# A change to a kernel

A Trainium2 kernel in Tile. Each change is traced through the code before it is run; then its result is given, and at the end why.

## The inputs

From the reference program:

~~~python
D_MODEL = 2048
BATCH = 1
SEQ = 256
DEPTH = 1
GRID_W = 64
MEM_LEN = 256
ATT_HEAD_DIM = 128
ATT_WIDTH = D_MODEL // 2
ATT_HEADS = ATT_WIDTH // ATT_HEAD_DIM
ATT_KV_HEADS = 2
Q_BLOCK = 128
ROPE_THETA = 10000.0
ML_WIDTH = D_MODEL - ATT_WIDTH
ML_HEADS = 4
ML_V_DIM = ML_WIDTH // ML_HEADS
ML_QK_DIM = ML_V_DIM // 2
ML_CHUNK = 64
MIX_WIDTH = ATT_WIDTH + ML_WIDTH
IN_SPLITS = (ATT_WIDTH, ATT_KV_HEADS * ATT_HEAD_DIM, ATT_KV_HEADS * ATT_HEAD_DIM,
             ML_HEADS * ML_QK_DIM, ML_HEADS * ML_QK_DIM, ML_WIDTH, ML_WIDTH,
             2 * ML_HEADS, 2 * ML_HEADS)
IN_TOTAL = sum(IN_SPLITS)
XA_HEADS = 4
XA_HEAD_DIM = D_MODEL // XA_HEADS
PEER_HEADS = 8
PEER_NKEYS = 128
PEER_EXPERTS = PEER_NKEYS * PEER_NKEYS
PEER_TOPK = 16
PEER_QDIM = 256
PEER_BLOCK = 128
ALPHA = (2.0 * DEPTH) ** 0.25
BETA = (8.0 * DEPTH) ** -0.25
LN_EPS = 1e-5
RMS_EPS = 1e-6
kernel_name = "hybrid_attn_mlstm_peer_encoder"
_first_inputs = setup_inputs
~~~

The reference program's inputs, by name, type and shape:

~~~text
x: float32 [1, 256, 2048]
mem: float32 [1, 256, 2048]
w_in: float32 [1, 2048, 4624]
b_igate: float32 [1, 2, 4]
b_fgate: float32 [1, 2, 4]
att_q_norm: float32 [1, 128]
att_k_norm: float32 [1, 128]
ml_norm: float32 [1, 1024]
w_out: float32 [1, 2048, 2048]
ln1_g: float32 [1, 2048]
ln1_b: float32 [1, 2048]
xa_wq: float32 [1, 2048, 2048]
xa_wk: float32 [1, 2048, 2048]
xa_wv: float32 [1, 2048, 2048]
xa_wo: float32 [1, 2048, 2048]
ln2_g: float32 [1, 2048]
ln2_b: float32 [1, 2048]
peer_wq: float32 [1, 2048, 2048]
peer_subkeys: float32 [1, 8, 2, 128, 128]
peer_u: float32 [1, 16384, 2048]
peer_v: float32 [1, 16384, 2048]
ln3_g: float32 [1, 2048]
ln3_b: float32 [1, 2048]
~~~

## The kernel

This version passes the check below. Parts that the changes do not touch are left out, as marked.

~~~python
# ... lines 1 to 4 stand in the diff
from concourse import mybir
from concourse.masks import make_identity
F32 = mybir.dt.float32
F32R = mybir.dt.float32r
U32 = mybir.dt.uint32
AF = mybir.ActivationFunctionType
ALU = mybir.AluOpType
AX = mybir.AxisListType
P = 128
T = 256
NT = 2
D = 2048
KT = D // P
ALPHA = 2.0 ** 0.25
LN_EPS = 1e-5
RMS_EPS = 1e-6
# ... lines 21 to 27 stand in the diff
         dbg=None, nq=NQ):
    nc = tc.nc
    V, S, G, PE = nc.vector, nc.scalar, nc.gpsimd, nc.tensor
    dbg = dbg or {}
    def dump(name, ap):
        if name in dbg:
            nc.sync.dma_start(dbg[name], ap)
    ctx = ExitStack()
    def pool(name, bufs=1, space=None, stack=ctx):
        kw = {"space": space} if space is not None else {}
        return stack.enter_context(tc.tile_pool(name=name, bufs=bufs, **kw))
# ... lines 39 to 48 left out
    dram = pool("dram", 1, bass.MemoryType.DRAM)
    def tp_tile(name):
        return ps_tp.tile([P, 512], F32, name=name, tag="tp")
    def ms_tile(name):
        return ps_ms.tile([P, 512], F32, name=name, tag="ms")
    def pj_tile(name):
        return ps_pj.tile([P, 512], F32, name=name, tag="pj")
    def raw_tile(name):
        return raw_p.tile([P, 2048], F32, name=name, tag="raw")
    ident = cp.tile([P, P], F32, name="ident")
    make_identity(nc, ident)
    iota = cp.tile([P, P], F32, name="iota")
    G.iota(iota, [[1, P]], channel_multiplier=0, allow_small_or_imprecise_dtypes=True)
    eps_c = cp.tile([P, 2], F32, name="eps_c")
    G.memset(eps_c[:, 0:1], RMS_EPS)
    G.memset(eps_c[:, 1:2], LN_EPS)
    def copy_on(eng, dst, src):
        if eng == 0:
            S.copy(dst, src)
        else:
            V.tensor_copy(dst, src)
    def split(hi, lo, src):
        S.copy(hi, src)
        V.tensor_tensor(lo, src, hi.bitcast(F32), ALU.subtract)
    def rsqrt(dst, src, scale, eps_ap, tmp_pool, n, nm):
        v = tmp_pool.tile([P, n], F32, name=f"rsv_{nm}", tag=f"rsv{n}")
        t = tmp_pool.tile([P, n], F32, name=f"rst_{nm}", tag=f"rst{n}")
        V.tensor_scalar(v, src, scale, eps_ap, ALU.mult, ALU.add)
        S.activation(t, v, AF.Ln)
        S.activation(dst, t, AF.Exp, scale=-0.5)
        V.tensor_tensor(t, dst, dst, ALU.mult)
        V.tensor_tensor(t, t, v, ALU.mult)
        V.tensor_scalar(t, t, -0.5, 1.5, ALU.mult, ALU.add)
        V.tensor_tensor(dst, dst, t, ALU.mult)
# ... lines 83 to 85 left out
    def op_chunk(op, src, kg, nm):
        xs = raw_tile(f"{nm}s{kg}")[:, :1024].rearrange("p (k t) -> p k t", k=4)
        nc.sync.dma_start(xs, src[kg])
        hv, lv = op[0][:, kg * 4:kg * 4 + 4, :], op[1][:, kg * 4:kg * 4 + 4, :]
        split(hv, lv, xs)
    def proj_gen(op, w, width, nm, consumer, ps_tile=None, before=None):
        ps = [(ps_tile or pj_tile)(f"{nm}_ps{t}") for t in range(NT)]
        for kg in range(4):
            if before is not None:
                before(kg)
            raw = raw_tile(f"{nm}_r{kg}").rearrange("p (k c) -> p k c", k=4)[:, :, :width]
            nc.sync.dma_start(raw, w[kg])
            for k2 in range(2):
                hi = hi_p.tile([P, 1024], F32R, name=f"{nm}_h{kg}{k2}", tag="hi")
                lo = lo_p.tile([P, 1024], F32R, name=f"{nm}_l{kg}{k2}", tag="lo")
                hv = hi.rearrange("p (k c) -> p k c", k=2)[:, :, :width]
                lv = lo.rearrange("p (k c) -> p k c", k=2)[:, :, :width]
                split(hv, lv, raw[:, 2 * k2:2 * k2 + 2, :])
                for kk in range(2):
                    k = kg * 4 + k2 * 2 + kk
                    st, sp = k == 0, k == KT - 1
                    for t in range(NT):
                        s = slice(t * P, (t + 1) * P)
                        PE.matmul(ps[t][:, :width], op[0][:, k, s], hv[:, kk, :], start=st, stop=False)
                        PE.matmul(ps[t][:, :width], op[1][:, k, s], hv[:, kk, :], start=False, stop=False)
# ... lines 111 to 122 stand in the diff
    opA_p = pool("opA", 1, None, st1)
    st2 = ExitStack()
    ap_ = pool("attn", 1, None, st2)
    ap2 = pool("attn2", 2, None, st2)
    xop = new_op(opA_p, "xT")
    csr = raw_tile("csr")
# ... lines 129 to 132 left out
    nc.scalar.dma_start(grow[:, 0, :], att_q_norm.to_broadcast([P, P]))
    nc.scalar.dma_start(grow[:, 1, :], att_k_norm.to_broadcast([P, P]))
    bgate = ap_.tile([P, 16], F32, name="bgate")
    nc.scalar.dma_start(bgate[:, 0:8], b_igate.rearrange("o a b -> o (a b)").to_broadcast([P, 8]))
    nc.scalar.dma_start(bgate[:, 8:16], b_fgate.rearrange("o a b -> o (a b)").to_broadcast([P, 8]))
    tabc = ap_.tile([P, 2, NT, P], F32, name="tabc")
    tabs = ap_.tile([P, 2, NT, P], F32, name="tabs")
    for w_ in range(2):
        V.tensor_tensor(tabc[:, w_], cs[:, 0], grow[:, w_].unsqueeze(1).to_broadcast([P, NT, P]), ALU.mult)
        for hf in range(2):
            dst = tabs[:, w_].rearrange("p n (g h f) -> p n g h f", g=2, h=2)
            sn = cs[:, 1].rearrange("p n (g h f) -> p n g h f", g=2, h=2)
            gr = grow[:, w_].rearrange("p (g h f) -> p g h f", g=2, h=2)
            for n in range(NT):
                V.tensor_tensor(dst[:, n, :, hf, :], sn[:, n, :, hf, :], gr[:, :, 1 - hf, :], ALU.mult)
# ... lines 148 to 152 left out
    so = ap_.tile([P, NT, 1024], F32, name="so")
    gt = ap_.tile([P, NT, 16], F32, name="gt")
    G.memset(mva[:, :, :, 256:257], 1.0)
    def to_hA(c0):
        def f(ps):
            for t in range(NT):
                copy_on(t, hA[:, t, c0:c0 + 512], ps[t])
        return f
    def softmax_rows(sp, p, nblk, scale, nm):
        mx = ap2x.tile([P, nblk], F32, name=f"mx{nm}", tag=f"mx{nblk}")
        ls = ap2x.tile([P, nblk], F32, name=f"ls{nm}", tag=f"ls{nblk}")
        V.tensor_reduce(mx, sp, AX.X, ALU.max)
        V.tensor_scalar(mx, mx, -scale, None, ALU.mult)
        for j in range(nblk):
            S.activation(p[:, j, :], sp[:, j, :], AF.Exp, bias=mx[:, j:j + 1], scale=scale,
                         accum_out=ls[:, j:j + 1])
        V.reciprocal(ls, ls)
        for j in range(nblk):
            V.tensor_scalar(p[:, j, :], p[:, j, :], ls[:, j:j + 1], None, ALU.mult)
    ap2x = ap2
    def rope():
        ss = ap_.tile([P, NT, 10], F32, name="ss")
        for tt in range(NT):
            for h in range(10):
# ... lines 177 to 182 stand in the diff
        for tt in range(NT):
            for h0, nh, w_ in ((8, 2, 1), (0, 4, 0), (4, 4, 0)):
                qv = hA[:, tt, h0 * P:(h0 + nh) * P].rearrange("p (h f) -> p h f", h=nh)
                V.tensor_tensor(qv, qv, rs[:, tt, h0:h0 + nh].unsqueeze(2).to_broadcast([P, nh, P]), ALU.mult)
                t1 = ap2.tile([P, 4, P], F32, name=f"rt1_{tt}{h0}", tag="rt1", bufs=1)[:, :nh]
                t2 = ap2.tile([P, 4, P], F32, name=f"rt2_{tt}{h0}", tag="rt2")[:, :nh]
                q6 = qv.rearrange("p h (g a f) -> p h g a f", g=2, a=2)
                t6 = t2.rearrange("p h (g a f) -> p h g a f", g=2, a=2)
                s6 = tabs[:, w_, tt].rearrange("p (g a f) -> p g a f", g=2, a=2)
                for g_ in range(2):
                    for hf in range(2):
                        G.tensor_tensor(t6[:, :, g_, hf, :], q6[:, :, g_, 1 - hf, :],
# ... lines 195 to 200 stand in the diff
            tp = tp_tile(nm)
            for j in range(2):
                for tt in range(NT):
                    PE.transpose(tp[:, j * T + tt * P:j * T + (tt + 1) * P],
# ... lines 205 to 215 stand in the diff
                for j in range(2):
                    PE.matmul(sp[:, j * T:(j + 1) * T], qT[:, j, tt * P:(tt + 1) * P], kT[:, kv, :],
                              start=True, stop=True)
# ... lines 219 to 224 stand in the diff
                for sc in range(2):
                    for tt in range(NT):
                        PE.transpose(tp[:, sc * T + tt * P:sc * T + (tt + 1) * P],
                                     pts[tt][:, j, sc * P:(sc + 1) * P], ident)
                pT = ap2.tile([P, 2, T], F32, name=f"gpT{hp}{j}", tag="pT")
                copy_on(j, pT.rearrange("p a b -> p (a b)"), tp)
# ... lines 231 to 236 stand in the diff
    def mgates():
        V.tensor_tensor(gt, gt, bgate.unsqueeze(1).to_broadcast([P, NT, 16]), ALU.add)
        az = ap_.tile([P, NT, 8], F32, name="az")
        zf = gt[:, :, 8:16]
        S.activation(az, zf, AF.Abs)
        S.activation(az, az, AF.Exp, scale=-1.0)
        S.activation(az, az, AF.Ln, bias=1.0)
        V.scalar_tensor_tensor(zf, zf, 0.0, az, ALU.min, ALU.subtract)
        rows = raw_tile("gate_rows")
        li, lf, b = (rows[:4, i * 512:(i + 1) * 512].rearrange("p (a b) -> p a b", a=2) for i in range(3))
        zz = rows[:4, 1536:1536 + T]
        for dst, c0 in ((li, 0), (lf, 8)):
            tp = tp_tile(f"gtp{c0}")
            for d in range(2):
                for tt in range(NT):
                    PE.transpose(tp[:4, d * T + tt * P:d * T + (tt + 1) * P],
                                 gt[:, tt, c0 + 4 * d:c0 + 4 * d + 4], ident)
            V.tensor_copy(dst.rearrange("p a b -> p (a b)"), tp[:4, :])
# ... lines 255 to 260 stand in the diff
            V.tensor_tensor_scan(dr(b, d), dr(lf, d), zz, 0.0, ALU.add, ALU.add)
        V.tensor_tensor(li, li, b, ALU.subtract)
        for d in range(2):
            V.tensor_tensor_scan(dr(nM, d), dr(li, d), dr(li, d), 0.0, ALU.max, ALU.max)
# ... lines 265 to 270 stand in the diff
            for d in range(2):
                for tt in range(NT):
                    o = ((q * 2 + d) * NT + tt) * 4
                    PE.transpose(tp[:, o:o + 4], src[:, d, tt * P:(tt + 1) * P], ident[:4, :4])
        V.tensor_copy(col.rearrange("p a b c d -> p (a b c d)"), tp[:, :32])
        sel = ap_.tile([4, 4, P], F32, name="sel")
        V.tensor_copy(sel, ident[:4, :4].unsqueeze(2).to_broadcast([4, 4, P]))
        msk = ap_.tile([P, 2, P], F32, name="msk")
        G.memset(msk, 0.0)
        G.affine_select(msk[:, 0, :], msk[:, 0, :], pattern=[[1, P]], compare_op=ALU.is_ge, fill=NEG,
                        base=0, channel_multiplier=-1)
        G.affine_select(msk[:, 1, :], msk[:, 1, :], pattern=[[-1, P]], compare_op=ALU.is_ge, fill=NEG,
                        base=0, channel_multiplier=1)
# ... lines 284 to 289 stand in the diff
        tp = tp_tile(f"mqkp{h}")
        for tt in range(NT):
            PE.transpose(tp[:, tt * P:(tt + 1) * P], hA[:, tt, 1536 + h * P:1536 + (h + 1) * P], ident)
            PE.transpose(tp[:, T + tt * P:T + (tt + 1) * P], mk[:, tt, h * P:(h + 1) * P], ident)
        S.copy(qkT.rearrange("p a b -> p (a b)"), tp)
        sT = ms_tile(f"msT{h}")
        for st in range(2):
            PE.matmul(sT[:, st * T:(st + 1) * T], qkT[:, 1, st * P:(st + 1) * P], qkT[:, 0, :],
# ... lines 298 to 303 stand in the diff
            PE.matmul(bc[:, :T], sel[:, h, :], nM[:, d, :], start=True, stop=True)
            dd = ap2.tile([P, 3, P], F32, name=f"mD{h}{d}", tag="mD")
            V.tensor_tensor(dd[:, 0:2, :], bc[:, :T].rearrange("p (a b) -> p a b", a=2),
                            msk[:, d, :].unsqueeze(1).to_broadcast([P, 2, P]), ALU.add)
            for st in range(2):
                S.activation(dd[:, st, :], dd[:, st, :], AF.Exp, bias=col[:, 0, d, st, h:h + 1])
            so_, to_ = (0, 1) if d == 0 else (1, 0)
            S.activation(dd[:, 2, :], bc[:, to_ * P:(to_ + 1) * P], AF.Exp, bias=col[:, 0, d, so_, h:h + 1])
            for st in range(2):
# ... lines 313 to 318 stand in the diff
                o = ms_tile(f"mo{h}{tt}{d}")
                off = (d == 0 and tt == 1) or (d == 1 and tt == 0)
                PE.matmul(o[:, :257], W[d][:, tt, :], mva[:, tt, h, :], start=True, stop=not off)
                if off:
                    PE.matmul(o[:, :257], W[d][:, 2, :], mva[:, 1 - tt, h, :], start=False, stop=True)
                r = ap2.tile([P, 1], F32, name=f"mr{h}{tt}{d}", tag=f"mr{d}")
                V.tensor_tensor(r, o[:, 256:257], col[:, 1, d, tt, h:h + 1], ALU.max)
                V.scalar_tensor_tensor(r, o[:, 256:257], -1.0, r, ALU.mult, ALU.max)
                V.reciprocal(r, r)
                hv = hm[:, tt, h * 256:(h + 1) * 256]
                if d == 0:
                    S.activation(hv, o[:, :256], AF.Copy, scale=r)
                else:
# ... lines 332 to 337 stand in the diff
        rsqrt(rs.rearrange("p a b -> p (a b)"), mss.rearrange("p a b -> p (a b)"),
              1.0 / 256, eps_c[:, 0:1], ap_, 8, "ml")
        for tt in range(NT):
            for h in range(4):
                c = slice(h * 256, (h + 1) * 256)
                V.scalar_tensor_tensor(hm[:, tt, c], hm[:, tt, c], rs[:, tt, h:h + 1], so[:, tt, c],
                                       ALU.mult, ALU.mult)
        for kp in range(4):
            tp = tp_tile(f"mltp{kp}")
            for j in range(2):
                for tt in range(NT):
                    k = kp * 2 + j
                    PE.transpose(tp[:, j * T + tt * P:j * T + (tt + 1) * P], hm[:, tt, k * P:(k + 1) * P], ident)
            sl = slice(8 + kp * 2, 10 + kp * 2)
            split(mixop[0][:, sl, :], mixop[1][:, sl, :], tp.rearrange("p (a b) -> p a b", a=2))
    mlrow = raw_tile("mlrow")
    def sig(dst, src):
# ... lines 355 to 361 stand in the diff
        for t in range(NT):
            copy_on(t, mk[:, t, :], ps[t])
    def c_mv(h0):
        def f(ps):
            for t in range(NT):
                copy_on(t, mva[:, t, h0:h0 + 2, 0:256], ps[t].rearrange("p (a b) -> p a b", a=2))
        return f
# ... lines 369 to 375 stand in the diff
    def c_mo(c0, w):
        def f(ps):
            for t in range(NT):
# ... lines 379 to 402 stand in the diff
    st2.close()
    st2 = ExitStack()
    cr_ = pool("cross", 1, None, st2)
    cr2 = pool("cross2", 2, None, st2)
    ap2x = cr2
    res = acc_p.tile([P, NT, D], F32, name="res1", tag="acc")
    for tt in range(NT):
        nc.sync.dma_start(res[:, tt, :], x[0, tt * P:(tt + 1) * P, :])
    def add_res(bn, blk):
        def f(ps):
            c = slice(blk * 512, (blk + 1) * 512)
            for t in range(NT):
                V.scalar_tensor_tensor(res[:, t, c], res[:, t, c], ALPHA, ps[t], ALU.mult, ALU.add)
                V.bn_stats(bn[:, t, blk, :], res[:, t, c])
        return f
    def ln_stats(bn, nm, pl):
# ... lines 419 to 424 left out
        V.scalar_tensor_tensor(nb, mv[:, :, 0], -1.0, rs, ALU.mult, ALU.mult)
        return rs, nb, mv
    def ln_to_op(op, bn, li_, nm, pl, pl2):
        rs, nb, mv = ln_stats(bn, nm, pl)
        for blk in range(4):
            c = slice(blk * 512, (blk + 1) * 512)
            S.activation(res[:, 0, c], res[:, 0, c], AF.Identity, bias=nb[:, 0:1], scale=rs[:, 0:1])
            V.tensor_scalar(res[:, 1, c], res[:, 1, c], rs[:, 1:2], nb[:, 1:2], ALU.mult, ALU.add)
            for kp in range(2):
                tp = tp_tile(f"{nm}tp{blk}{kp}")
                tm = pl2.tile([P, 2, T], F32, name=f"{nm}tm{blk}{kp}", tag="lntm")
                k0 = blk * 4 + kp * 2
                for j in range(2):
                    for tt in range(NT):
                        PE.transpose(tp[:, j * T + tt * P:j * T + (tt + 1) * P],
                                     res[:, tt, (k0 + j) * P:(k0 + j + 1) * P], ident)
                for j in range(2):
                    V.tensor_scalar(tm[:, j, :], tp[:, j * T:(j + 1) * T],
                                    lnc[:, 2 * li_, k0 + j:k0 + j + 1], lnc[:, 2 * li_ + 1, k0 + j:k0 + j + 1],
                                    ALU.mult, ALU.add)
                hv, lv = op[0][:, k0:k0 + 2, :], op[1][:, k0:k0 + 2, :]
                S.copy(hv, tm)
                V.tensor_tensor(lv, tm, hv.bitcast(F32), ALU.subtract)
    def ln_res(g_row, b_row, nm):
        gr = raw_tile(f"{nm}g")
        br = raw_tile(f"{nm}b")
        nc.sync.dma_start(gr, g_row.to_broadcast([P, D]))
        nc.sync.dma_start(br, b_row.to_broadcast([P, D]))
        for t in range(NT):
            G.tensor_tensor(res[:, t, :], res[:, t, :], gr, ALU.mult)
            G.tensor_tensor(res[:, t, :], res[:, t, :], br, ALU.add)
    bn1 = cr_.tile([P, NT, 4, 6], F32, name="bn1")
    for blk in range(4):
        proj(mixop, w_out[blk], 512, f"wo{blk}", add_res(bn1, blk))
# ... lines 459 to 461 left out
    for kg in range(4):
        op_chunk(mop, memT, kg, "m")
    ckT = cr_.tile([P, KT, T], F32, name="ckT")
    cv = cr_.tile([P, NT, D], F32, name="cv")
    def block_T(dst, ps, nm):
        kb = cr2.tile([P, NT, 512], F32, name=f"kb{nm}", tag="kb")
        for t in range(NT):
            copy_on(t, kb[:, t, :], ps[t])
        for kp in range(2):
            tp = tp_tile(f"{nm}btp{kp}")
            for j in range(2):
                for tt in range(NT):
                    PE.transpose(tp[:, j * T + tt * P:j * T + (tt + 1) * P],
                                 kb[:, tt, (kp * 2 + j) * P:(kp * 2 + j + 1) * P], ident)
            copy_on(kp, dst[:, kp * 2:kp * 2 + 2, :], tp.rearrange("p (a b) -> p a b", a=2))
    for blk in range(4):
        proj(mop, xa_wk[blk], 512, f"wk{blk}",
             lambda ps, blk=blk: block_T(ckT[:, blk * 4:blk * 4 + 4, :], ps, f"k{blk}"))
    def c_v(blk):
        def f(ps):
            for t in range(NT):
                copy_on(t, cv[:, t, blk * 512:(blk + 1) * 512], ps[t])
        return f
    for blk in range(4):
        proj(mop, xa_wv[blk], 512, f"wv{blk}", c_v(blk))
    ln_res(ln1_g, ln1_b, "l1r")
    oop = new_op(opA_p, "oT")
    def cross_head(h):
        def f(ps):
            qT = cr2.tile([P, 4, T], F32, name=f"cqT{h}", tag="cqT")
            block_T(qT, ps, f"q{h}")
            sp = ms_tile(f"csp{h}")
            for tt in range(NT):
                for k in range(4):
                    PE.matmul(sp[:, tt * T:(tt + 1) * T], qT[:, k, tt * P:(tt + 1) * P], ckT[:, h * 4 + k, :],
# ... lines 497 to 499 left out
            tp = tp_tile(f"cpt{h}")
            for sc in range(2):
                for tt in range(NT):
                    PE.transpose(tp[:, sc * T + tt * P:sc * T + (tt + 1) * P],
                                 p[:, tt, sc * P:(sc + 1) * P], ident)
            pT = cr2.tile([P, 2, T], F32, name=f"cpT{h}", tag="cpT")
            S.copy(pT.rearrange("p a b -> p (a b)"), tp)
            for kp in range(2):
                o = ms_tile(f"co{h}{kp}")
                for j in range(2):
                    c0 = h * 512 + (kp * 2 + j) * P
                    for sc in range(2):
                        PE.matmul(o[:, j * T:(j + 1) * T], cv[:, sc, c0:c0 + P], pT[:, sc, :],
# ... lines 513 to 516 left out
    for h in range(4):
        proj(x1op, xa_wq[h], 512, f"wq{h}", cross_head(h))
    bn2 = cr_.tile([P, NT, 4, 6], F32, name="bn2")
    for blk in range(4):
        proj(oop, xa_wo[blk], 512, f"wx{blk}", add_res(bn2, blk))
    x2op = new_op(opB_p, "x2T")
    ln_to_op(x2op, bn2, 1, "l2", cr_, cr2)
    dump("x2_h", x2op[0].bitcast(F32))
    dump("x2_l", x2op[1].bitcast(F32))
    st2.close()
    st1.close()
# ... lines 528 to 554 stand in the diff
                    for tt in range(NT):
                        PE.transpose(tp[:, j * T + tt * P:j * T + (tt + 1) * P],
                                     qb[:, tt, (kp * 2 + j) * P:(kp * 2 + j + 1) * P], ident)
                copy_on(0, qT[:, kp * 2:kp * 2 + 2, :], tp.rearrange("p (a b) -> p a b", a=2))
            for tt in range(NT):
                sp = ms_tile(f"pss{blk}{tt}")
                for j in range(4):
                    PE.matmul(sp[:, j * P:(j + 1) * P], qT[:, j, tt * P:(tt + 1) * P], skT[:, blk * 4 + j, :],
# ... lines 563 to 574 stand in the diff
        def done(h):
            g = ghp.tile([P, NT, 512], F32, name=f"gh{q}", tag="gh")
# ... lines 577 to 609 stand in the diff
                for j in range(2):
                    ev = eq[:, j * 16:(j + 1) * 16, :]
# ... lines 612 to 654 stand in the diff
    atp = pool("at", 2, None, stV)
    Gt = {}
# ... lines 657 to 663 stand in the diff
        ah = aop.tile([P, 4, T], F32R, name=f"ah{q}", tag="ah")
        al = aop.tile([P, 4, T], F32R, name=f"al{q}", tag="al")
        for b in range(2):
            tp = tp_tile(f"ta{q}_{b}")
            for a in range(2):
                for t in range(NT):
                    PE.transpose(tp[:, a * T + t * P:a * T + (t + 1) * P],
                                 ghs[q][:, t, (2 * b + a) * P:(2 * b + a + 1) * P], ident)
# ... lines 672 to 679 stand in the diff
            V.tensor_tensor(al[:, sl, :], at, ah[:, sl, :].bitcast(F32), ALU.subtract)
# ... lines 681 to 687 stand in the diff
            nc.sync.dma_start(v, peer_v[q, half, ip])
            for ii in range(2):
                a = ip * 2 + ii
                vh = hi_p.tile([P, 1024], F32R, name=f"vh{q}{half}{a}", tag="hi")
                vl = lo_p.tile([P, 1024], F32R, name=f"vl{q}{half}{a}", tag="lo")
                S.copy(vh, v[:, ii, :])
                V.tensor_tensor(vl, v[:, ii, :], vh.bitcast(F32), ALU.subtract)
                st, sp = a == 0, a == 3
                for t in range(NT):
                    s = slice(t * P, (t + 1) * P)
                    for c in range(2):
                        dd = slice(c * 512, (c + 1) * 512)
                        PE.matmul(o[t][c], ah[:, a, s], vh[:, dd], start=st, stop=False)
                        PE.matmul(o[t][c], al[:, a, s], vh[:, dd], start=False, stop=False)
                for t in range(NT):
                    s = slice(t * P, (t + 1) * P)
                    for c in range(2):
                        dd = slice(c * 512, (c + 1) * 512)
                        PE.matmul(o[t][c], ah[:, a, s], vl[:, dd], start=False, stop=sp)
        for t in range(NT):
            for c in range(2):
                dd = slice(half * 1024 + c * 512, half * 1024 + (c + 1) * 512)
                if q == 0:
# ... lines 711 to 716 stand in the diff
        Agen(q)
# ... lines 718 to 726 stand in the diff
    nc.sync.dma_start(gr, ln3_g.to_broadcast([P, D]))
    nc.sync.dma_start(br, ln3_b.to_broadcast([P, D]))
    for blk in range(4):
        c = slice(blk * 512, (blk + 1) * 512)
# ... lines 731 to 737 stand in the diff
    ctx.close()
_OUTS = [((1, 256, 2048), 'float32')]
def _rope_tables():
    import numpy as np
    t = np.arange(256)
    inv = (np.float32(10000.0) ** (-np.arange(32, dtype=np.float32) / np.float32(32))).astype(np.float32)
# ... lines 744 to 748 left out
def _layout(inputs):
    import numpy as np
# ... lines 751 to 755 left out
    r = {"x": a["x"], "xT": cols(a["x"]), "memT": cols(a["mem"]),
         "w_inA": blocks(a["w_in"][0][:, :4096], 512), "w_inB": blocks(a["w_in"][0][:, 4096:], 264)}
    for n in ("b_igate", "b_fgate", "att_q_norm", "att_k_norm", "ml_norm"):
# ... lines 759 to 767 left out
    r["peer_wq"] = blocks(a["peer_wq"][0], 512)
    r["subkeysT"] = a["peer_subkeys"][0].reshape(16, P, P).transpose(2, 0, 1)
    r["peer_uT"] = a["peer_u"][0].reshape(NQ, 512, 4, 4, P).transpose(0, 2, 4, 3, 1)
# ... lines 771 to 775 left out
def kernel(**inputs):
    import numpy as _np
    import concourse.bacc as _bacc
    import concourse.tile as _tile
    from concourse import mybir as _mybir
    from concourse.bass_utils import run_bass_kernel_spmd as _run
    nc = _bacc.Bacc("TRN2", target_bir_lowering=False, num_devices=1)
    arrays, args = {}, []
    for name, a in _layout(inputs).items():
        arrays[f"in_{name}_dram"] = a
        args.append(nc.dram_tensor(f"in_{name}_dram", a.shape, _mybir.dt.from_np(a.dtype), kind="ExternalInput").ap())
    for i, (shape, dtype) in enumerate(_OUTS):
        dt = _mybir.dt.from_np(_np.dtype(dtype))
        args.append(nc.dram_tensor(f"out_{i}_dram", shape, dt, kind="ExternalOutput").ap())
# ... lines 790 to 794 left out
~~~

## The check

Each version is built for the chip and then run in the instruction-level simulator with its race detector on. The run must end, and the outputs must be finite and agree with the reference within bounds. A version can fail by a data race, a semaphore race, a deadlock, NaN or inf, wrong values, a read of memory that it has not written, or a refusal by the build. The simulator fills memory that was never written with NaN and refuses most reads of bytes that still belong to an earlier tile. Tile gives a tile its slot at its first write; tiles of one tag take their slots in the order in which the code first writes them, while other ready work may be reordered; a deadlock over slots is found when the kernel is built.

## Change 1, to the kernel above

~~~diff
--- before.py
+++ after.py
@@ -1,4 +1,5 @@
 import math
+from collections import deque
 from contextlib import ExitStack
 import concourse.bass as bass
 import concourse.tile as tile
@@ -21,7 +22,7 @@
 NEG = -1.0e30
 HEADS = 8
 NQ = 32
-LEAD = 10
+LEAD = 12
 def body(tc, x, xT, memT, w_inA, w_inB, b_igate, b_fgate, att_q_norm, att_k_norm, ml_norm, w_out,
          ln1_g, ln1_b, xa_wq, xa_wk, xa_wv, xa_wo, ln2_g, ln2_b, lncol,
          peer_wq, subkeysT, peer_uT, peer_v, ln3_g, ln3_b, cos_t, sin_t, out,
@@ -111,12 +112,19 @@
                     for t in range(NT):
                         s = slice(t * P, (t + 1) * P)
                         PE.matmul(ps[t][:, :width], op[0][:, k, s], lv[:, kk, :], start=False, stop=sp)
-            if kg == 1:
-                yield
-        consumer(ps)
-    def proj(*a, **k):
+            if kg == 3:
+                consumer(ps)
+            yield
+    side = deque()
+    def step(n):
+        while n > 0 and side:
+            if next(side[0], "end") == "end":
+                side.popleft()
+            else:
+                n -= 1
+    def proj(*a, n=0, **k):
         for _ in proj_gen(*a, **k):
-            pass
+            step(n)
     lnc = cp.tile([P, 4, KT], F32, name="lnc")
     nc.scalar.dma_start(lnc, lncol)
     st1 = ExitStack()
@@ -177,6 +185,7 @@
                 scr = ap2.tile([P, 256], F32, name=f"sq{tt}{h}", tag="sq")
                 S.activation(scr[:, :P], hA[:, tt, h * P:(h + 1) * P], AF.Square,
                              accum_out=ss[:, tt, h:h + 1])
+            yield
         rs = ap_.tile([P, NT, 10], F32, name="rs")
         rsqrt(rs.rearrange("p a b -> p (a b)"), ss.rearrange("p a b -> p (a b)"),
               1.0 / P, eps_c[:, 0:1], ap_, 20, "qk")
@@ -195,6 +204,7 @@
                                         s6[:, g_, hf, :].unsqueeze(1).to_broadcast([P, nh, 32]), ALU.mult)
                 V.tensor_tensor(t1, qv, tabc[:, w_, tt].unsqueeze(1).to_broadcast([P, nh, P]), ALU.mult)
                 V.tensor_tensor(qv, t1, t2, ALU.add)
+                yield
     def gqa():
         kT = ap_.tile([P, 2, T], F32, name="kT")
         def heads_T(dst, h0, nm):
@@ -205,11 +215,13 @@
                                  hA[:, tt, (h0 + j) * P:(h0 + j + 1) * P], ident)
             V.tensor_copy(dst.rearrange("p a b -> p (a b)"), tp)
         heads_T(kT, 8, "kTtp")
+        yield
         scale = P ** -0.5
         for hp in range(4):
             kv = hp // 2
             qT = ap2.tile([P, 2, T], F32, name=f"qT{hp}", tag="qT")
             heads_T(qT, hp * 2, f"qTtp{hp}")
+            yield
             pts = []
             for tt in range(NT):
                 sp = ms_tile(f"gsp{hp}{tt}")
@@ -219,6 +231,7 @@
                 p = ap2.tile([P, 2, T], F32, name=f"gp{hp}{tt}", tag=f"gp{tt}", bufs=1)
                 softmax_rows(sp.rearrange("p (a b) -> p a b", a=2), p, 2, scale, f"g{hp}{tt}")
                 pts.append(p)
+                yield
             o = ms_tile(f"go{hp}")
             for j in range(2):
                 tp = tp_tile(f"gpt{hp}{j}")
@@ -231,6 +244,7 @@
                 for sc in range(2):
                     PE.matmul(o[:, j * T:(j + 1) * T], hA[:, sc, 1280 + kv * P:1280 + (kv + 1) * P],
                               pT[:, sc, :], start=sc == 0, stop=sc == 1)
+                yield
             split(mixop[0][:, hp * 2:hp * 2 + 2, :], mixop[1][:, hp * 2:hp * 2 + 2, :],
                      o.rearrange("p (a b) -> p a b", a=2))
     ml = {}
@@ -255,6 +269,7 @@
         nM = ap_.tile([4, 2, T], F32, name="nM")
         eg = lf
         G.memset(zz, 0.0)
+        yield
         def dr(a, d):
             return a[:, d, :] if d == 0 else a[:, d, ::-1]
         for d in range(2):
@@ -265,6 +280,7 @@
         V.tensor_tensor(eg, b, nM, ALU.add)
         S.activation(eg.rearrange("p a b -> p (a b)"), eg.rearrange("p a b -> p (a b)"), AF.Exp, scale=-1.0)
         V.tensor_scalar(nM, nM, -1.0, None, ALU.mult)
+        yield
         col = ap_.tile([P, 2, 2, NT, 4], F32, name="gcol")
         tp = tp_tile("gcoltp")
         for q, src in ((0, li), (1, eg)):
@@ -284,6 +300,7 @@
         ml.update(nM=nM, col=col, sel=sel, msk=msk)
         mss = ap_.tile([P, NT, 4], F32, name="mss")
         ml.update(hm=hm, mss=mss)
+        yield
     def mlstm(h):
         nM, col, sel, msk, hm, mss = (ml[k] for k in ("nM", "col", "sel", "msk", "hm", "mss"))
         qkT = ap2.tile([P, 2, T], F32, name=f"mqkT{h}", tag="mqkT")
@@ -298,6 +315,7 @@
                       start=True, stop=True)
         sS = ap2.tile([P, 2, T], F32, name=f"msS{h}", tag="msS", bufs=1)
         S.activation(sS.rearrange("p a b -> p (a b)"), sT, AF.Copy, scale=P ** -0.5)
+        yield
         W = []
         for d in range(2):
             bc = tp_tile(f"mbc{h}{d}")
@@ -313,6 +331,7 @@
                 V.tensor_tensor(dd[:, st, :], sS[:, st, st * P:(st + 1) * P], dd[:, st, :], ALU.mult)
             V.tensor_tensor(dd[:, 2, :], sS[:, so_, to_ * P:(to_ + 1) * P], dd[:, 2, :], ALU.mult)
             W.append(dd)
+            yield
         for tt in range(NT):
             ps = []
             for d in range(2):
@@ -332,6 +351,7 @@
                     V.scalar_tensor_tensor(hv, o[:, :256], r, hv, ALU.mult, ALU.add)
             scr = ap2.tile([P, 256], F32, name=f"msq{h}{tt}", tag="sq")
             S.activation(scr, hv, AF.Square, accum_out=mss[:, tt, h:h + 1])
+            yield
     def mlstm_out():
         hm, mss = ml["hm"], ml["mss"]
         rs = ap_.tile([P, NT, 4], F32, name="mrs")
@@ -355,7 +375,7 @@
         S.activation(dst, src, AF.Exp, scale=-1.0)
     def sig2(c):
         for tt in range(NT):
-            G.tensor_scalar(so[:, tt, c], so[:, tt, c], 1.0, None, ALU.add)
+            V.tensor_scalar(so[:, tt, c], so[:, tt, c], 1.0, None, ALU.add)
             V.reciprocal(so[:, tt, c], so[:, tt, c])
             G.tensor_tensor(so[:, tt, c], so[:, tt, c], mlrow[:, c], ALU.mult)
     def c_mk(ps):
@@ -369,7 +389,7 @@
     def c_g(ps):
         for t in range(NT):
             V.tensor_copy(gt[:, t, :], ps[t][:, 248:264])
-        mgates()
+        side.append(mgates())
         for t in range(NT):
             sig(so[:, t, 776:1024], ps[t][:, 0:248])
         sig2(slice(776, 1024))
@@ -379,24 +399,27 @@
                 sig(so[:, t, c0:c0 + w], ps[t][:, :w])
             sig2(slice(c0, c0 + w))
         return f
-    xchunk = lambda kg: op_chunk(xop, xT, kg, "x")
-    proj(xop, w_inA[2], 512, "p2", to_hA(1024), before=xchunk)
-    nc.scalar.dma_start(mlrow[:, :1024], ml_norm.to_broadcast([P, 1024]))
-    proj(xop, w_inA[0], 512, "p0", to_hA(0))
-    proj(xop, w_inA[1], 512, "p1", to_hA(512))
-    rope()
-    proj(xop, w_inB[1], 264, "pg", c_g)
-    gqa()
-    proj(xop, w_inA[3], 512, "p3", to_hA(1536))
-    proj(xop, w_inA[4], 512, "p4", c_mk)
-    proj(xop, w_inA[5], 512, "p5", c_mv(0))
-    mlstm(0)
-    mlstm(1)
-    proj(xop, w_inA[6], 512, "p6", c_mv(2))
-    mlstm(2)
-    mlstm(3)
-    proj(xop, w_inA[7], 512, "p7", c_mo(0, 512))
-    proj(xop, w_inB[0], 264, "p8", c_mo(512, 264))
+    def xchunk(kg):
+        op_chunk(xop, xT, kg, "x")
+        if kg == 3:
+            nc.scalar.dma_start(mlrow[:, :1024], ml_norm.to_broadcast([P, 1024]))
+    proj(xop, w_inB[1], 264, "pg", c_g, before=xchunk)
+    proj(xop, w_inA[2], 512, "p2", to_hA(1024), n=1)
+    proj(xop, w_inA[0], 512, "p0", to_hA(0), n=1)
+    proj(xop, w_inA[1], 512, "p1", to_hA(512), n=1)
+    side.append(rope())
+    side.append(gqa())
+    proj(xop, w_inA[3], 512, "p3", to_hA(1536), n=2)
+    proj(xop, w_inA[4], 512, "p4", c_mk, n=2)
+    proj(xop, w_inA[5], 512, "p5", c_mv(0), n=2)
+    side.append(mlstm(0))
+    side.append(mlstm(1))
+    proj(xop, w_inA[6], 512, "p6", c_mv(2), n=3)
+    side.append(mlstm(2))
+    side.append(mlstm(3))
+    proj(xop, w_inA[7], 512, "p7", c_mo(0, 512), n=4)
+    proj(xop, w_inB[0], 264, "p8", c_mo(512, 264), n=4)
+    step(1000)
     mlstm_out()
     dump("att_h", mixop[0].bitcast(F32))
     dump("att_l", mixop[1].bitcast(F32))
@@ -528,27 +551,35 @@
     stU = ExitStack()
     ghp = pool("gh", min(LEAD, nq), None, stU)
     sm_ = pool("small", 1, None, stU)
-    gd = dram.tile([P, 8, P, 32], F32, name="gate_dram")
+    gd = dram.tile([P, 16, P, 16], F32, name="gate_dram")
     stA = ExitStack()
     ta = pool("topA", 1, None, stA)
     ta2 = pool("topA2", 2, None, stA)
+    toh = pool("toh", 6, None, stA)
     skT = ta.tile([P, 16, P], F32, name="skT")
     nc.sync.dma_start(skT, subkeysT)
-    slT = sm_.tile([P, 3, T], F32, name="slT")
-    tvs = [sm_.tile([P, 16, 16], F32, name=f"tv{t}") for t in range(NT)]
-    tis = [sm_.tile([P, 16, 16], U32, name=f"ti{t}") for t in range(NT)]
+    slT = ta.tile([P, 3, T], F32, name="slT")
+    tvs = [ta.tile([P, 16, 16], F32, name=f"tv{t}") for t in range(NT)]
+    tis = [ta.tile([P, 16, 16], U32, name=f"ti{t}") for t in range(NT)]
     def top16(vals, idx, src, scratch):
         V.max(vals[:, 0:8], src)
         V.max_index(idx[:, 0:8], vals[:, 0:8], src)
         V.match_replace(scratch, vals[:, 0:8], src, -3.0e38)
         V.max(vals[:, 8:16], scratch)
         V.max_index(idx[:, 8:16], vals[:, 8:16], scratch)
+    def topk1(blk, tt, sS):
+        for j in range(4):
+            scr = ta2.tile([P, P], F32, name=f"scr{blk}{tt}{j}", tag="scr")
+            top16(tvs[tt][:, blk * 4 + j, :], tis[tt][:, blk * 4 + j, :], sS[:, j, :], scr)
+            if j % 2:
+                yield
     def c_pq(blk):
         def f(ps):
-            qb = ta.tile([P, NT, 512], F32, name=f"pqb{blk}", tag="pqb")
+            qbT = raw_tile(f"pqb{blk}")
+            qb = qbT[:, :1024].rearrange("p (n c) -> p n c", n=NT)
             for t in range(NT):
                 copy_on(t, qb[:, t, :], ps[t])
-            qT = ta.tile([P, 4, T], F32, name=f"pqT{blk}", tag="pqT")
+            qT = qbT[:, 1024:].rearrange("p (k t) -> p k t", k=4)
             for kp in range(2):
                 tp = tp_tile(f"pqtp{blk}{kp}")
                 for j in range(2):
@@ -563,12 +594,10 @@
                               start=True, stop=True)
                 sS = ta2.tile([P, 4, P], F32, name=f"psS{blk}{tt}", tag="psS")
                 S.copy(sS.rearrange("p a b -> p (a b)"), sp)
-                for j in range(4):
-                    scr = ta2.tile([P, P], F32, name=f"scr{blk}{tt}{j}", tag="scr")
-                    top16(tvs[tt][:, blk * 4 + j, :], tis[tt][:, blk * 4 + j, :], sS[:, j, :], scr)
+                side.append(topk1(blk, tt, sS))
         return f
     for blk in range(4):
-        proj(x2op, peer_wq[blk], 512, f"pq{blk}", c_pq(blk))
+        proj(x2op, peer_wq[blk], 512, f"pq{blk}", c_pq(blk), n=1)
     ln_res(ln2_g, ln2_b, "l2r")
     ghs = {}
     def Ugen(q):
@@ -577,33 +606,29 @@
             for t in range(NT):
                 S.activation(g[:, t, :], h[t], AF.Gelu)
             ghs[q] = g
-        return proj_gen(x2op, peer_uT[q], 512, f"u{q}", done, ps_tile=ms_tile)
-    for q in range(min(LEAD, nq)):
-        for _ in Ugen(q):
-            pass
-    iF = [sm_.tile([P, HEADS, 16], F32, name=f"iF{t}") for t in range(NT)]
-    jF = [sm_.tile([P, HEADS, 16], F32, name=f"jF{t}") for t in range(NT)]
-    bS = [sm_.tile([P, HEADS, 16], F32, name=f"bS{t}") for t in range(NT)]
-    for tt in range(NT):
+        return proj_gen(x2op, peer_uT[q], 512, f"u{q}", done, ps_tile=pj_tile if q < LEAD else ms_tile)
+    def topk2(tt):
+        iF, jF, bS = (ta2.tile([P, HEADS, 16], F32, name=f"{n}{tt}", tag=n) for n in ("iF", "jF", "bS"))
         tf = ta2.tile([P, 16, 16], F32, name=f"tf{tt}", tag="tf")
         V.tensor_copy(tf, tis[tt])
+        tvv = tvs[tt].rearrange("p (h c) a -> p h c a", c=2)
+        tff = tf.rearrange("p (h c) a -> p h c a", c=2)
         for hp in range(4):
             cand = ta2.tile([P, 2, 16, 16], F32, name=f"cand{tt}{hp}", tag="cand")
-            tvv = tvs[tt].rearrange("p (h c) a -> p h c a", c=2)
-            tff = tf.rearrange("p (h c) a -> p h c a", c=2)
             pos = ta2.tile([P, 2, 16], U32, name=f"pos{tt}{hp}", tag="pos")
             for j in range(2):
                 h = hp * 2 + j
                 V.tensor_tensor(cand[:, j], tvv[:, h, 0, :].unsqueeze(2).to_broadcast([P, 16, 16]),
                                 tvv[:, h, 1, :].unsqueeze(1).to_broadcast([P, 16, 16]), ALU.add)
                 scr = ta2.tile([P, 256], F32, name=f"scc{tt}{h}", tag="scc")
-                top16(bS[tt][:, h, :], pos[:, j, :], cand[:, j].rearrange("p a b -> p (a b)"), scr)
+                top16(bS[:, h, :], pos[:, j, :], cand[:, j].rearrange("p a b -> p (a b)"), scr)
+                yield
             ab = ta2.tile([P, 2, 2, 16], U32, name=f"ab{tt}{hp}", tag="ab")
             V.tensor_scalar(ab[:, 0], pos, 4, None, ALU.logical_shift_right)
             V.tensor_scalar(ab[:, 1], pos, 15, None, ALU.bitwise_and)
             abf = ta2.tile([P, 2, 2, 16], F32, name=f"abf{tt}{hp}", tag="abf")
             V.tensor_copy(abf, ab)
-            for c, dst in ((0, iF[tt]), (1, jF[tt])):
+            for c, dst in ((0, iF), (1, jF)):
                 eq = ta2.tile([P, 32, 16], F32, name=f"eq{tt}{hp}{c}", tag="eq")
                 V.tensor_tensor(eq, abf[:, c].rearrange("p h k -> p (h k)").unsqueeze(2).to_broadcast([P, 32, 16]),
                                 iota[:, :16].unsqueeze(1).to_broadcast([P, 32, 16]), ALU.is_equal)
@@ -612,43 +637,50 @@
                     G.tensor_tensor(ev, ev, tff[:, hp * 2 + j, c, :].unsqueeze(1).to_broadcast([P, 16, 16]),
                                     ALU.mult)
                 V.tensor_reduce(dst[:, hp * 2:hp * 2 + 2, :].rearrange("p h k -> p (h k)"), eq, AX.X, ALU.add)
+            yield
         mxs = ta2.tile([P, HEADS], F32, name=f"mxs{tt}", tag="mxs")
-        V.tensor_copy(mxs, bS[tt][:, :, 0])
-        V.tensor_tensor(bS[tt], bS[tt], mxs.unsqueeze(2).to_broadcast([P, HEADS, 16]), ALU.subtract)
-        S.activation(bS[tt], bS[tt], AF.Exp)
-        V.tensor_reduce(mxs, bS[tt], AX.X, ALU.add)
+        V.tensor_copy(mxs, bS[:, :, 0])
+        V.tensor_tensor(bS, bS, mxs.unsqueeze(2).to_broadcast([P, HEADS, 16]), ALU.subtract)
+        S.activation(bS, bS, AF.Exp)
+        V.tensor_reduce(mxs, bS, AX.X, ALU.add)
         V.reciprocal(mxs, mxs)
-        V.tensor_tensor(bS[tt], bS[tt], mxs.unsqueeze(2).to_broadcast([P, HEADS, 16]), ALU.mult)
+        V.tensor_tensor(bS, bS, mxs.unsqueeze(2).to_broadcast([P, HEADS, 16]), ALU.mult)
         tp = tp_tile(f"sltp{tt}")
-        for i, src in enumerate((iF[tt], jF[tt], bS[tt])):
+        for i, src in enumerate((iF, jF, bS)):
             PE.transpose(tp[:, i * P:(i + 1) * P], src.rearrange("p h k -> p (h k)"), ident)
         V.tensor_copy(slT[:, :, tt * P:(tt + 1) * P], tp[:, :3 * P].rearrange("p (a b) -> p a b", a=3))
+        V.tensor_scalar(niT[:, tt * P:(tt + 1) * P], slT[:, 0, tt * P:(tt + 1) * P], -1.0, None, ALU.mult)
+        yield
+    niT = ta.tile([P, T], F32, name="niT")
+    def gates(tt):
+        for tch in range(tt * 8, tt * 8 + 8):
+            stg = raw_tile(f"stg{tch}").rearrange("p (i t) -> p i t", i=P)
+            for t4 in range(4):
+                gp = ms_tile(f"gp{tch}_{t4}")
+                for t1 in range(4):
+                    t = tch * 16 + t4 * 4 + t1
+                    ohj = toh.tile([P, P], F32, name=f"ohj{t}", tag="ohj")
+                    ohi = toh.tile([P, P], F32, name=f"ohi{t}", tag="ohi")
+                    V.tensor_scalar(ohj, iota, slT[:, 1, t:t + 1], slT[:, 2, t:t + 1], ALU.is_equal, ALU.mult)
+                    if t1 % 2:
+                        S.activation(ohi, iota, AF.Abs, bias=niT[:, t:t + 1])
+                        S.activation(ohi, ohi, AF.Relu, bias=1.0, scale=-1.0)
+                    else:
+                        V.tensor_scalar(ohi, iota, slT[:, 0, t:t + 1], None, ALU.is_equal)
+                    PE.matmul(gp[:, t1 * P:(t1 + 1) * P], ohj, ohi, start=True, stop=True)
+                S.copy(stg[:, :, t4 * 4:(t4 + 1) * 4].rearrange("p i t -> p t i"),
+                       gp.rearrange("p (t i) -> p t i", t=4))
+                yield
+            nc.sync.dma_start(gd[:, tch], stg)
+    for tt in range(NT):
+        side.append(topk2(tt))
+        side.append(gates(tt))
+    for q in range(min(LEAD, nq)):
+        for _ in Ugen(q):
+            step(2)
+    step(1000)
     dump("slT", slT)
     stA.close()
-    stB = ExitStack()
-    tb = pool("topB", 2, None, stB)
-    toh = pool("toh", 6, None, stB)
-    niT = tb.tile([P, T], F32, name="niT", bufs=1)
-    V.tensor_scalar(niT, slT[:, 0, :], -1.0, None, ALU.mult)
-    for tch in range(8):
-        stg = tb.tile([P, P, 32], F32, name=f"stg{tch}", tag="stg")
-        for t4 in range(8):
-            gp = pj_tile(f"gp{tch}_{t4}")
-            for t1 in range(4):
-                t = tch * 32 + t4 * 4 + t1
-                ohj = toh.tile([P, P], F32, name=f"ohj{t}", tag="ohj")
-                ohi = toh.tile([P, P], F32, name=f"ohi{t}", tag="ohi")
-                V.tensor_scalar(ohj, iota, slT[:, 1, t:t + 1], slT[:, 2, t:t + 1], ALU.is_equal, ALU.mult)
-                if t1 % 2:
-                    S.activation(ohi, iota, AF.Abs, bias=niT[:, t:t + 1])
-                    S.activation(ohi, ohi, AF.Relu, bias=1.0, scale=-1.0)
-                else:
-                    V.tensor_scalar(ohi, iota, slT[:, 0, t:t + 1], None, ALU.is_equal)
-                PE.matmul(gp[:, t1 * P:(t1 + 1) * P], ohj, ohi, start=True, stop=True)
-            S.copy(stg[:, :, t4 * 4:(t4 + 1) * 4].rearrange("p i t -> p t i"),
-                   gp.rearrange("p (t i) -> p t i", t=4))
-        nc.sync.dma_start(gd[:, tch], stg)
-    stB.close()
     stV = ExitStack()
     gp_ = pool("gate", 2, None, stV)
     aop = pool("aop", 2, None, stV)
@@ -657,7 +689,7 @@
     am = {}
     def Agen(q):
         if q % 2 == 0:
-            gg = gp_.tile([P, 8, 8, 32], F32, name=f"G{q}", tag="G")
+            gg = gp_.tile([P, 16, 8, 16], F32, name=f"G{q}", tag="G")
             nc.sync.dma_start(gg, gd[:, :, q * 4:q * 4 + 8, :])
             Gt[0] = gg
         gg = Gt[0]
@@ -672,8 +704,8 @@
             at = atp.tile([P, 2, T], F32, name=f"at{q}_{b}", tag="at")
             i0 = (q % 2) * 4 + 2 * b
             for a in range(2):
-                V.tensor_tensor(at[:, a, :].rearrange("p (c t) -> p c t", c=8),
-                                tp[:, a * T:(a + 1) * T].rearrange("p (c t) -> p c t", c=8),
+                V.tensor_tensor(at[:, a, :].rearrange("p (c t) -> p c t", c=16),
+                                tp[:, a * T:(a + 1) * T].rearrange("p (c t) -> p c t", c=16),
                                 gg[:, :, i0 + a, :], ALU.mult)
             sl = slice(2 * b, 2 * b + 2)
             S.copy(ah[:, sl, :], at)
@@ -681,7 +713,8 @@
         am[q] = (ah, al)
         ghs.pop(q)
     def Vhalf(q, half):
-        o = [[pj_tile(f"o{t}{c}_{q}{half}") for c in range(2)] for t in range(NT)]
+        free = q >= nq - LEAD and half == 1
+        o = [[(ms_tile if free and t == 0 else pj_tile)(f"o{t}{c}_{q}{half}") for c in range(2)] for t in range(NT)]
         ah, al = am[q]
         for ip in range(2):
             v = raw_tile(f"v{q}_{half}_{ip}").rearrange("p (i d) -> p i d", i=2)
@@ -711,6 +744,8 @@
                     V.scalar_tensor_tensor(res[:, t, dd], res[:, t, dd], ALPHA, o[t][c], ALU.mult, ALU.add)
                 else:
                     V.tensor_tensor(res[:, t, dd], res[:, t, dd], o[t][c], ALU.add)
+                if q == nq - 1:
+                    V.bn_stats(bn3[:, t, half * 2 + c, :], res[:, t, dd])
     bn3 = sm_.tile([P, NT, 4, 6], F32, name="bn3")
     for q in range(nq):
         ug = Ugen(q + LEAD) if q + LEAD < nq else iter(())
@@ -718,9 +753,7 @@
         for half in range(2):
             Vhalf(q, half)
             next(ug, None)
-    for blk in range(4):
-        for t in range(NT):
-            V.bn_stats(bn3[:, t, blk, :], res[:, t, blk * 512:(blk + 1) * 512])
+            next(ug, None)
     rs, nb, mv = ln_stats(bn3, "l3", sm_)
     gr = raw_tile("l3g")
     br = raw_tile("l3b")
@@ -731,7 +764,7 @@
         for t in range(NT):
             S.activation(res[:, t, c], res[:, t, c], AF.Identity, bias=nb[:, t:t + 1], scale=rs[:, t:t + 1])
             V.tensor_tensor(res[:, t, c], res[:, t, c], gr[:, c], ALU.mult)
-            G.tensor_tensor(res[:, t, c], res[:, t, c], br[:, c], ALU.add)
+            (G if t else V).tensor_tensor(res[:, t, c], res[:, t, c], br[:, c], ALU.add)
             nc.sync.dma_start(out[0, t * P:(t + 1) * P, c], res[:, t, c])
     stV.close()
     stU.close()
~~~

### Trace

1. Hunks in order, no judgement.
 - `deque` import; `LEAD` 10 to 12, so pool `gh` has 12 slots of [P,2,512] F32 (4 KiB).
 - `proj_gen` yields after every `kg`, consumer inside `kg == 3`; new `side`, `step`, and `proj(..., n=0)`.
 - `rope`, `gqa`, `mgates`, `mlstm` become generators: tags `gp0/gp1`, `qT`, `mD`, `msS`, `ms`, `tp`, and raw tile `gate_rows`.
 - `sig2`: one op from G to V. `c_g` queues `mgates()`.
 - Projection order: pg first, then p2, p0, p1, p3 to p8 with side work; the `mlrow` DMA moves into `xchunk(3)`.
 - `gd` is [P,16,P,16]; `slT`, `tvs`, `tis` move to `ta`; `toh` moves to stA; `topk1` is queued; `qb`/`qT` share one raw tile.
 - `topk2` and `gates` generators run beside U; `gp` in `ms`, U in `pj` for q < LEAD; `stg` is a raw tile; stB is removed.
 - `Agen` uses c=16; `Vhalf` uses `ms` for t=0 in late second halves; `bn_stats` moves into `Vhalf`; one more `next(ug)`; a final add is split G/V.

2. Generator mechanics. `proj_gen` gives 4 yields, and the consumer is emitted before the fourth. `step` pops on "end" without lowering n; side generators yield None, so "end" is unambiguous. Code after a last yield runs on the popping call. `step(0)` does nothing. Do cross projections pick up leftovers? `step(1000)` before `mlstm_out()` empties the queue. Closed.

3. pg first. `c_g` reads `mlrow[:, c]` in `sig2` with c = 776..1024. `xchunk(3)` issues the DMA into `mlrow[:, :1024]` before the fourth chunk's matmuls, and `c_g` follows, so the write precedes in program order and Tile adds the wait. `bgate` is loaded before the tables. `sig2`'s V op is SBUF to SBUF, legal.

4. mgates beside p2 (n=1). Segments: kg0 transposes `gt`, fills li and lf, zeroes zz; kg1 scans; kg2 builds `col`, `sel`, `msk` and `ml`; kg3 pops. `rows` stays live over p2's r1 and r2. Raw slots needed together: `mlrow`, `rows`, one chunk, so three. The raw count is in left-out lines. Could fewer block? r1's DMA would wait for `rows`, whose remaining readers need neither r1 nor p2's sums. Those readers are ready work the scheduler may take, so no cycle appears in printed lines.

5. rope and gqa order. rope reads hA columns 0..1280; `to_hA(1024)`, `to_hA(0)`, `to_hA(512)` are emitted before `side.append(rope())`. Yields: rope 2+6 = 8, gqa 1+4*5 = 21, total 29. p3, p4, p5 give 24 steps; p6 gives 12. The queue is FIFO, so mlstm(0) starts only after gqa ends. p3 writes hA 1536..2048 while rope uses 0..1280: disjoint.

6. mlstm inputs. mlstm(0) and (1) need hA 1536.., `mk` and `mva` heads 0 and 1: p3, p4, p5, all emitted before the append. mlstm(2) and (3) need `c_mv(2)`, p6, also before their append. Four times five yields is 20; 49 in all against 68 steps, and the drain covers any rest before `mlstm_out`.

7. Tiles held over yields. In gqa, `o = ms_tile` lives over the j yields, and `pts` holds gp0 and gp1 at bufs=1. Does another user of `ms` cut in? Only one side generator is active at a time, and projections p0 to p8 use `pj` with consumers that only copy. The next hp writes gp0 after both j loops have emitted its readers. `mD` has two slots and W holds exactly two; the next head comes later. The accumulation into `o` keeps its own bank, and j=0 is complete before j=1's `start` clears bits, which the Trainium skill says leaves data intact. Closed.

8. `psS` with deferred `topk1`. Each c_pq writes two sS (two slots). Suspicion: the consumer at kg3 precedes that kg's step, so are old reads still unemitted? blk0 kg3: append A0, B0, step gives A0 j=0,1. blk1 kg0: A0 j=2,3. kg1: pop A0, B0 j=0,1. kg2: B0 j=2,3. kg3: c_pq(1) writes new sS with all old readers emitted. The same pattern repeats for blk2 and blk3. Closed by exact count.

9. `qbT`: 1024 = 2*512 for qb, 1024 = 4*256 for qT; 2048 total, matching `raw_tile`. All users are inside the consumer.

10. topk2 and gates. Queue: rest of A3 and B3, topk2(0), gates(0), topk2(1), gates(1). So `tvs`, `tis` are full before topk2. `iF`, `jF`, `bS` have every head written before the transposes. `niT` is bound before any generator runs and its half is written with `slT`'s half. gates(0): tch 0..7, t = tch*16+t4*4+t1 from 0 to 127; gates(1): 128 to 255. Each reads only its half. 93 yields against 96 steps, then `step(1000)` before `dump` and `stA.close()`.

11. `stg`: [P,128,16] = 2048 elements; four copies fill t 0..15, then one DMA to `gd[:, tch]`. It holds a raw slot over four yields while U loads raw chunks. Cycle? Later raw writes queue behind stg's first copy, which needs topk2 and `gp`, none of which needs a later raw chunk. U's splits free earlier chunks. No cycle seen. `gp` is in `ms`, U sums in `pj` (two tiles per q), transposes in `tp`: distinct tags, each tile a full bank. G never touches PSUM.

12. Layout into Agen. gd[j, c, i, t] and `gg` [P,16,8,16] from `gd[:, :, q*4:q*4+8, :]`; `at` splits 256 as 16*16; token = c*16+t on both sides. Reads of gd follow all writes, and the DRAM tile carries the dependency.

13. V phase. `ug` now needs four nexts; two per half times two halves gives kg0..kg3 with `done` at the last. gh: Agen(q) reads ghs[q], then `done` for q+12 writes; live tiles are q+1..q+12, 12 slots. First: q=0 gives U(12); last: q=19 gives U(31). `free` needs q >= 20, when `ug` is empty, so two `ms` tiles are available: U already held two. Half 1 then uses two `ms` and two `pj`.

14. `bn3` is bound before the loop; at q=31 block half*2+c matches dd = half*1024+c*512, emitted after the final add. All eight entries are written before `ln_stats`.

15. Space. PEER, KiB: gh 48; ta 8+3+4+1 = 16; ta2 about 21.3; toh 6; x2op 32; res 16: about 139. Previously stB gave gh 40, tb 33, toh 6, moved small tiles about 10, plus the same 48: about 137. Growth is about 2. The attention phase, with the same raw/hi/lo pools, holds xop 32, mixop 32, hA (the acc pool's tile, of which hm is a view) 16, so and mva about 16, the rest of attn and attn2 about 45: about 141, slightly larger, and already fitting. stV falls to 36. No sign of overflow, though the pool lines are left out.

16. Weighing. No unordered access, unwritten read or index error was found. The riskiest new access is `sS` read late by `topk1`; the step count in blk1, with B0's last reads at kg2 before the consumer at kg3, closes it. The remaining doubt is the unseen raw slot count. The forecast is a pass.

Verdict before the run: it passes the check (chance of passing: 86 in 100).

### Result

The version passed the check.

## Why change 1 passed

A near version read memory that it had not written, or went out of bounds:

~~~text
RuntimeError: Attempt to read data for sbuf tensor mlrow_135 (id: 23) accessed memory that's uninitialized
~~~

From that version to this one:

~~~diff
--- before.py
+++ after.py
@@ -400,7 +400,9 @@
             sig2(slice(c0, c0 + w))
         return f
-    xchunk = lambda kg: op_chunk(xop, xT, kg, "x")
+    def xchunk(kg):
+        op_chunk(xop, xT, kg, "x")
+        if kg == 3:
+            nc.scalar.dma_start(mlrow[:, :1024], ml_norm.to_broadcast([P, 1024]))
     proj(xop, w_inB[1], 264, "pg", c_g, before=xchunk)
-    nc.scalar.dma_start(mlrow[:, :1024], ml_norm.to_broadcast([P, 1024]))
     proj(xop, w_inA[2], 512, "p2", to_hA(1024), n=1)
     proj(xop, w_inA[0], 512, "p0", to_hA(0), n=1)
~~~

The place most likely to break was the gate columns' early consumer. Change 1 moves the `pg` projection to the front, and its consumer `c_g` ends in `sig2(slice(776, 1024))`, which reads `mlrow[:, c]` in `G.tensor_tensor(so[:, tt, c], so[:, tt, c], mlrow[:, c], ALU.mult)`. In the kernel before the change, the `mlrow` DMA followed the `p2` projection and `pg` came later, so the write preceded the read in program order.

In this version the write stands in `xchunk`: `if kg == 3: nc.scalar.dma_start(mlrow[:, :1024], ml_norm.to_broadcast([P, 1024]))`. `proj_gen` calls `before(kg)` at the head of the fourth trip, and calls `consumer(ps)` at that trip's end, so the DMA is traced first and Tile makes the multiply wait for it.

In the near version the DMA stood after `proj(xop, w_inB[1], 264, "pg", c_g, before=xchunk)`. There the multiply was traced before any write to `mlrow`, so no dependency could put the write first; the message names exactly that tensor as uninitialized. The deciding rule, that Tile orders conflicting accesses by the order in which the code traces them, comes from the code and the message.

The trace in hindsight. The forecast was right. Step 3 decided it: the DMA in `xchunk(3)` precedes `c_g`'s read. Step 10's "93 yields against 96 steps" holds on a recount: for each of the two halves topk2 yields 8+4+1 = 13 and gates 8*4 = 32, so 90, plus topk1 leftovers: at the end of blk3's kg3 one of A3's two yields is taken, leaving A3 one and B3 two, so 93. One clause of step 7 is false: "projections p0 to p8 use `pj` with consumers that only copy". The consumer of p7 and p8 is `c_mo`, which runs `sig` (an `AF.Exp` activation) and `sig2`. The step's conclusion holds, since `c_mo` takes no `ms` tile. Steps 4, 11 and 15 rested on left-out pool lines and estimates; the pass settles that the build found space and no slot deadlock, while nothing is shown for the chip (not run).

To carry over. When a projection is moved to the front of a Tile kernel, check for every tile its consumer reads, such as a constant row loaded by DMA, that the load is traced before that consumer is called.
